# A change to a kernel

A Trainium2 kernel in raw Bass. Each change is traced through the code before it is run; then its result is given, and at the end why.

## The inputs

From the reference program:

~~~python
D_MODEL = 2048
BATCH = 1
SEQ = 512
DEPTH = 1
HEAD_DIM = 64
N_Q_HEADS = 16
N_KV_HEADS = 2
GROUP = N_Q_HEADS // N_KV_HEADS
WINDOW = 128
BLOCK = 128
ROT_DIM = HEAD_DIM // 4
ROPE_THETA = 500000.0
Q_W = N_Q_HEADS * HEAD_DIM
KV_W = N_KV_HEADS * HEAD_DIM
SSM_W = D_MODEL // 2
SSM_GC = 16
SSM_G = SSM_W // SSM_GC
SSM_P = 64
D_FF = 4 * D_MODEL
MIX_W = Q_W + SSM_W
IN_W = Q_W + 2 * KV_W + SSM_W + 2 * D_MODEL
EPS = 1e-6
kernel_name = "hybrid_swa_sink_s5_gated_block"
_drawn_inputs = setup_inputs
def setup_inputs(seed: int = 0) -> dict:
    key = jax.random.key(seed)
    ks = jax.random.split(key, 24)
    f32 = jnp.float32
    nrm = lambda k, shp, s: jax.random.normal(k, shp, f32) * s
    x = jax.random.normal(ks[0], (BATCH, SEQ, D_MODEL), f32)
    gain = lambda k: 1.0 + nrm(k, (DEPTH, D_MODEL), 0.02)
    n_idx = jnp.arange(SSM_P, dtype=f32)
    lam_re = -0.5 + nrm(ks[9], (DEPTH, SSM_G, SSM_P), 0.01)
    lam_im = jnp.pi * n_idx[None, None, :] + nrm(ks[10], (DEPTH, SSM_G, SSM_P), 0.01)
    log_dt = jax.random.uniform(ks[11], (DEPTH, SSM_G), f32, math.log(1e-3), math.log(1e-1))
    return {
        "x": x,
        "norm_mix_pre": gain(ks[1]),
        "norm_mix_post": gain(ks[2]),
        "norm_mlp_pre": gain(ks[3]),
        "norm_mlp_post": gain(ks[4]),
        "w_in": nrm(ks[5], (DEPTH, D_MODEL, IN_W), D_MODEL ** -0.5),
        "sinks": nrm(ks[6], (DEPTH, N_Q_HEADS), 0.5),
        "lam_re": lam_re,
        "lam_im": lam_im,
        "log_dt": log_dt,
        "b_re": nrm(ks[12], (DEPTH, SSM_G, SSM_P, SSM_GC), (2 * SSM_GC) ** -0.5),
        "b_im": nrm(ks[13], (DEPTH, SSM_G, SSM_P, SSM_GC), (2 * SSM_GC) ** -0.5),
        "c_re": nrm(ks[14], (DEPTH, SSM_G, SSM_GC, SSM_P), (2 * SSM_P) ** -0.5),
        "c_im": nrm(ks[15], (DEPTH, SSM_G, SSM_GC, SSM_P), (2 * SSM_P) ** -0.5),
        "d_skip": nrm(ks[16], (DEPTH, SSM_G, SSM_GC), 1.0),
        "w_glu": nrm(ks[17], (DEPTH, SSM_W, 2 * SSM_W), SSM_W ** -0.5),
        "w_branch": nrm(ks[18], (DEPTH, MIX_W, D_MODEL), (MIX_W // 2) ** -0.5),
        "w_out": nrm(ks[19], (DEPTH, D_MODEL, D_MODEL), D_MODEL ** -0.5),
        "w_up": nrm(ks[20], (DEPTH, D_MODEL, D_FF), D_MODEL ** -0.5),
        "w_down": nrm(ks[21], (DEPTH, D_FF, D_MODEL), D_FF ** -0.5),
    }
def setup_inputs(seed=0):
    import zlib
    import numpy as np
    out = dict(_drawn_inputs(seed))
    spreads = {}
    factors = {'norm_mix_pre': 2.876,
     'norm_mix_post': 3.72,
     'norm_mlp_pre': 14.307,
     'norm_mlp_post': 52.522,
     'sinks': 6.081,
     'lam_re': 200.0,
     'lam_im': 38.0,
     'log_dt': 39.944,
     'b_re': 52.896,
     'b_im': 52.96,
     'c_re': 52.76,
     'c_im': 53.168}
    for name, (base, spread) in spreads.items():
        noise = np.random.default_rng([zlib.crc32(name.encode()), seed]).standard_normal(out[name].shape)
        drawn = base * np.exp(spread * noise) if base else spread * noise
        out[name] = __import__('jax').numpy.asarray(drawn.astype(out[name].dtype))
    for name, factor in factors.items():
        out[name] = (out[name] * factor).astype(out[name].dtype)
    return out
~~~

## The kernel

This version passes the check below. Parts that the changes do not touch are left out, as marked.

~~~python
from contextlib import ExitStack
import numpy as np
import concourse.bass as bass
from concourse import mybir
F32 = mybir.dt.float32
F32R = mybir.dt.float32r
I32 = mybir.dt.int32
ALU = mybir.AluOpType
ACT = mybir.ActivationFunctionType
AX = mybir.AxisListType.X
P = 128
T = 512
D = 2048
FF = 4 * D
HEAD = 64
N_Q, N_KV = 16, 2
SSM_W, SSM_G, SSM_C, SSM_S = 1024, 64, 16, 64
ROT, THETA = 16, 500000.0
EPS = 1e-6
KT = D // P
CT = SSM_W // P
ST = SSM_G * SSM_S // P
NW = SSM_S * CT
RING = 4
EJ = 8
QC = T // 2
LC = QC // 2
N_SSM0, SSM_PER = 37, 7
NPOW = 9
TT_N = T // P
U_Q, U_U, U_GATE = 0, 20, 36
U_GLU, U_BR, U_OUT, U_UP = 100, 116, 148, 180
N_GROUP = FF // 512
# ... lines 34 to 40 stand in the diff
WIN = 192
LOG2E = 1.4426950408889634
LN2_HI, LN2_LO = 0.693359375, -2.12194440e-4
MAGIC = 12582912.0
EXP_COEF = [1 / 5040., 1 / 720., 1 / 120., 1 / 24., 1 / 6., 0.5, 1.0]
TWO_PI = (6.28125, 0.00193500518798828125, 3.0199159819e-7)
PI_SAFE = 3.1415925
class Count:
    def __init__(self, sem):
        self.sem, self.n, self.turn, self.per = sem, 0, None, 0
    def value(self):
        return self.n if self.turn is None else self.turn * self.per + self.n
    def enter(self, turn, first, per):
        self.turn, self.per, self.at = turn, per, self.n
        self.n -= first * per
    def leave(self, first, end):
        done = self.n + first * self.per - self.at
        assert done == self.per, f"{self.sem}: {done} a turn, {self.per} given"
        self.n = self.at + (end - first) * self.per
        self.turn, self.per = None, 0
# ... lines 61 to 66 stand in the diff
    base = (nc.sbuf_base + 31) // 32 * 32
    def at(name, shape, kib, dt=F32):
        return nc.alloc_sbuf_tensor_at(name, [P] + shape, dt, offset=base + int(kib * 1024))
    RAW = at("w_raw", [RING, 4, 256], 0)
    WH = at("w_hi", [RING, 4, 256], 16, F32R)
    WL = at("w_lo", [RING, 4, 256], 32, F32R)
    HH = at("h_hi", [KT, T], 48, F32R)
    HL = at("h_lo", [KT, T], 80, F32R)
    YH = at("y_hi", [CT, T], 144, F32R)
    YL = at("y_lo", [CT, T], 160, F32R)
    OSH = at("o_ssm_hi", [CT, T], 80, F32R)
    OSL = at("o_ssm_lo", [CT, T], 96, F32R)
    ML = at("m_lo", [KT, T], 144, F32R)
    XT = at("x", [KT, T], 112)
    U = at("u", [CT, T], 112)
    Q = at("q", [8, T], 128)
    MH = at("m_hi", [KT, T], 112, F32R)
    NPB = 12
    PB = at("probs", [NPB, 2, 256], 144)
    PTB = at("probs_t", [2, 2, 4, P], 168)
    ROPE = at("rope", [2, T], 168)
    KV = at("kv_raw", [2, T], 172)
# ... lines 89 to 107 left out
    CST = [at(f"c_stage{k}", [2, 4, 2, 32], kib) for k, kib in enumerate((188.75, 202.5))]
    E = [at(f"rotation{k}", [4, 2, LC], kib) for k, kib in enumerate((191, 170.125))]
    PT = [at("rotation_tmp0", [2 * T // 2], 202.5), at("rotation_tmp1", [T], 164.125)]
    UHL = at("u_hi_lo", [2, T], 174.125, F32R)
    V = at("states", [2, 4, 2, QC + 2], 144)
    M0 = at("prod_cos", [2, QC], 160.125)
    M1 = at("prod_sin", [2, QC], 162.125)
    GS = at("gate_stage", [2, T], 178.125)
    BW = [at(f"b_weights{k}", [2, 2, 2, P], kib) for k, kib in enumerate((195, 166.125))]
    OAH = at("o_attn_hi", [CT, T], 48, F32R)
    OAL = at("o_attn_lo", [CT, T], 64, F32R)
    SG = at("glu_gate", [T], 176)
    OT = at("glu_out", [T], 178)
    GA = at("gate_attn", [2, T], 180)
    GB = at("gate_ssm", [2, T], 184)
    TA = at("branch_attn", [2, T], 188)
    TB = at("branch_sum", [2, T], 192)
    Z = at("mixed", [TT_N, D], 80)
    HL2 = at("h2_lo", [2, KT, 2 * P], 80, F32R)
    HH2 = at("h2_hi", [2, KT, 2 * P], 48, F32R)
    HH2F = at("x1_squares_unused", [D], 152)
    JUNK = at("squares_unused", [TT_N, T], 72)
# ... lines 130 to 135 stand in the diff
    WHD = [at(f"wd_hi{k}", [4, T], kib, F32R) for k, kib in enumerate((16, 24, 64))]
    WLD = [at(f"wd_lo{k}", [4, T], kib, F32R) for k, kib in enumerate((32, 40, 191))]
    ACC = at("mlp_acc", [2, 7, 2, T], 48)
    AF = [at(f"a_first_group{k}", [4, 2, 256], kib) for k, kib in enumerate((112, 120, 128, 136, 168, 104))]
    AS = [at(f"a_second_group{k}", [3, 2, 256], kib) for k, kib in enumerate((144, 150, 156, 162, 176, 182))]
    PLAIN = [at(f"wd_plain{k}", [4, T], kib) for k, kib in enumerate((128, 136, 168, 104))]
    X1F = [at(f"x1_back{t}", [D], kib) for t, kib in enumerate((144, 152, 160, 176))]
    G3 = at("gain_row_last", [D], 0)
    JUNK2 = at("final_squares_unused", [2, T], 8)
    DG = at("rstd_diagonal", [TT_N, P], 192)
    RSTD = at("rstd", [T], 199)
    IDENT = at("ident", [P], 201)
    ONES = at("ones", [P], 202)
    RSTD2 = at("rstd_mlp", [T], 202.5)
    G1C = at("gain_row", [T], 204.5)
    SSQ = at("row_square_sums", [TT_N, 4], 206.5)
    ROW = at("row_scalars", [8, TT_N], 206.5625)
    PW = at("powers", [NPOW, 2, ST], 204.5)
    MAG = at("decay_squared", [ST], 206.75)
    GAIN = at("gain", [4, KT], 206.875)
    COLS = at("cols", [32], 207.125)
# ... lines 157 to 164 left out
    with ExitStack() as ctx:
        main = ctx.enter_context(nc.psum_tensor("main", [P, 4, T], F32))
        side = ctx.enter_context(nc.psum_tensor("side", [P, 4, T], F32))
        def sem(name):
            return ctx.enter_context(nc.semaphore(name))
        raw_landed = [sem(f"raw_landed{s}") for s in range(RING)]
        hi_ready, lo_ready, unit_done = sem("hi_ready"), sem("lo_ready"), sem("unit_done")
# ... lines 172 to 194 left out
            sem("c_done"), sem("y_read"), sem("y_ready"))
        c_landed, bs_landed, gate_ready, gate_stored = (
            [sem("c_landed0"), sem("c_landed1")], sem("bs_landed"), sem("gate_ready"), sem("gate_stored"))
        rot_ready, pool_step, start_ready = sem("rot_ready"), sem("pool_step"), sem("start_ready")
        coef_ready, coef_turned, rows_ready, coef_stored, coef_landed = (
            sem("coef_ready"), sem("coef_turned"), sem("rows_ready"), sem("coef_stored"), sem("coef_landed"))
        ca_ready, bst_ready, cb_done, cbt_ready = (
            sem("ca_ready"), sem("bst_ready"), sem("cb_done"), sem("cbt_ready"))
        yh_ready, yl_ready, oah_ready, oal_ready = (
            sem("yh_ready"), sem("yl_ready"), sem("oah_ready"), sem("oal_ready"))
        sig_ready, osh_ready, osl_ready = sem("sig_ready"), sem("osh_ready"), sem("osl_ready")
        ga_landed, gb_landed, br_ready, mh_ready, ml_ready = (
            sem("ga_landed"), sem("gb_landed"), sem("br_ready"), sem("mh_ready"), sem("ml_ready"))
        sq_ready, row_done, row_std, x1_ready, x1_stored = (
            sem("sq_ready"), sem("row_done"), sem("row_std"), sem("x1_ready"), [sem(f"x1_stored{t}") for t in range(TT_N)])
        xr_landed, g1_landed, g3_landed = (
            [sem(f"xr_landed{t}") for t in range(TT_N)], sem("g1_landed"), sem("g3_landed"))
        turned, h2h_ready, h2l_ready, row_mixed = (
            sem("turned"), sem("h2h_ready"), sem("h2l_ready"), sem("row_mixed"))
        x1sq_ready, diag_ready, spread_done, rstd2_ready = (
            sem("x1sq_ready"), sem("diag_ready"), sem("spread_done"), sem("rstd2_ready"))
# ... lines 216 to 224 stand in the diff
        x1_back, out_ready, out_stored = sem("x1_back"), sem("out_ready"), sem("out_stored")
        dve_step = sem("dve_step")
        def x1_count(t, k):
            whole = t + 1 if t % 2 == 0 else t + k // 4 + 1
            return whole + 3 * (t // 2)
        def out_banks(i):
            return main if i % 2 else side
        S11, S12, S21, S22, S4, S5, S7 = range(7)
        FIRST = ((0, 3, S21), (1, 2, S5), (2, 1, S22), (3, 0, S12))
        SECOND = ((0, 2, S4), (1, 1, S7), (2, 0, S11))
        def is_first(s):
            return PASSES[s // PER][2]
        def column_of(s):
            return PASSES[s // PER][1]
        def pair_of(s):
            return PASSES[s // PER][0] * PER + s % PER
        def products_of(s):
            return FIRST if is_first(s) else SECOND
        def opens(s):
            p = s // PER
            return p == 0 or PASSES[p - 1][1:] != PASSES[p][1:]
        def closes(s):
            p = s // PER
            return s % PER == PER - 1 and (p + 1 == len(PASSES) or PASSES[p + 1][1:] != PASSES[p][1:])
        first_at, n_done, n_closed = [], [], 0
        for s in range(N_SET):
            first_at.append(n_closed)
            n_done.append(2 * sum(not closes(x) for x in range(s)))
            n_closed += len(products_of(s)) if closes(s) else 0
        N_PROD, N_DONE = n_closed, 2 * sum(not closes(x) for x in range(N_SET))
        def first_product(s):
            return first_at[s]
        def is_fresh(s):
            return PASSES.index(next(p for p in PASSES if p[1:] == PASSES[s // PER][1:])) in (s // PER, s // PER - 1) and s < 5 * PER
# ... lines 259 to 265 stand in the diff
        raw_sets = [s for s in range(N_SET) if is_first(s) or not is_early(s)]
        def third_of(s):
            return seconds.index(s)
        def raw_of(s):
            return raw_sets.index(s)
        def used(s, half):
            if s >= N_SET:
                return wd_done, N_DONE + 2 * (s - N_SET) + half + 1
            if closes(s):
                return prod_done, first_product(s) + (2 if half == 0 else len(products_of(s)))
            return wd_done, n_done[s] + half + 1
        def weights_of(s):
            return slice(0, 3) if is_first(s) else slice(1, 4)
        def set_buffer(s):
            return (s % 2, s % 2, s % 2, s % 2, 2, 0)[max(0, s - N_SET + 2)] if s >= N_SET else s % 2
        def pair_sums(s):
            raw = RAWD[raw_of(s) % 3]
            return TS[s % 2], raw, raw[:, slice(1, 3) if is_first(s) else slice(0, 2)]
        def set_part(s, half):
            if s >= N_SET:
                return PLAIN[s - N_SET][:, 2 * half:2 * half + 2]
            if half == (1 if is_first(s) else 0):
                return TS[s % 2][:]
            return RAWD[raw_of(s) % 3][:, 1:3] if is_first(s) else T3[third_of(s) % 2][:].unsqueeze(1)
        def part_ops(s, half):
            return slice(2 * half, 2 * half + (1 if half and s < N_SET and not is_first(s) else 2))
# ... lines 292 to 316 left out
        def _(sp):
            for h, landed in enumerate((first_raw, raw_landed[0])):
                sp.dma_start(RAW[:, 0, 2 * h:2 * h + 2],
                             wstream[0].rearrange("p (k m) -> p k m", k=4)[:, 2 * h:2 * h + 2]).then_inc(landed, 16)
            for k in (2, 3):
                sp.dma_start(XT[:, k], xT[k]).then_inc(x_first[k], 16)
            for n in range(1, RING):
                if n >= 2:
                    sp.wait_ge(*x_pair(n))
                sp.dma_start(RAW[:, n], wstream[n].rearrange("p (k m) -> p k m", k=4)).then_inc(raw_landed[n], 16)
            with sp.Fori(1, N_UNIT // RING) as i:
                for s in range(RING):
                    sp.wait_ge(lo_ready, (i - 1) * RING + s + 1)
                    sp.dma_start(RAW[:, s], wstream[i * RING + s].rearrange("p (k m) -> p k m", k=4)
                                 ).then_inc(raw_landed[s], 16)
            for n, s in enumerate(raw_sets):
                if n == 0:
                    sp.wait_ge(lo_ready, N_UNIT - 4)
                elif n < 3:
                    sp.wait_ge(lo_ready, N_UNIT - 3 + n)
                else:
                    x = raw_sets[n - 3]
                    if not is_early(x):
                        sp.wait_ge(wd_sum, summed.index(x) + 1)
                    if is_first(x):
                        sp.wait_ge(wd_lo, 2 * x + 1)
                    else:
                        sp.wait_ge(wd_third, thirds.index(x) + 1)
                if n == PER:
                    sp.wait_ge(a_stored, 16 * N_PAIR)
                    sp.wait_ge(unit_done, N_UNIT)
                    for kk in (4, 5):
                        sp.dma_start(AF[kk][:], a_dram[kk][:, 0:4]).then_inc(ax_landed[kk], 16)
                if n == PER + 3:
                    for kk in (4, 5):
                        sp.dma_start(AS[kk][:], a_dram[kk][:, 4:7]).then_inc(ay_landed[kk], 16)
                r, w = slice(1 if is_early(s) else 0, 3), weights_of(s)
                sp.dma_start(RAWD[n % 3][:, r], wdown[column_of(s), pair_of(s)][:, w.start + r.start:w.stop]
# ... lines 355 to 361 stand in the diff
                sp.dma_start(X1F[t][:], x1_dram[t]).then_inc(x1_back, 16)
            n = 0
            for t, parts in enumerate((1, 1, 1, 2)):
                for cb in range(2):
                    x = (first_rows, scaled_rows)[cb](t)
                    for c in range(parts):
                        n += 1
                        sp.wait_ge(out_ready, n)
                        r = slice(c * (2 // parts), (c + 1) * (2 // parts))
                        sp.dma_start(out[t][:, cb * 1024 + r.start * T:cb * 1024 + r.stop * T].rearrange("p (n c) -> p n c", c=T),
                                     x[:, r]).then_inc(out_stored, 16)
            sp.wait_ge(out_stored, 16 * n)
        @block.gpsimd
        def _(pool):
            nc.gpsimd.memset(ONES[:], 1.0).then_inc(ones_set, 1)
            for k in range(3):
                pool.dma_start(tmp[k][:], params[k]).then_inc(par_landed, 16)
            for r in range(2, KT // 2):
                if r < 5:
                    pool.wait_ge(x_first[r - 1], 16)
                else:
# ... lines 383 to 396 left out
            for q in range(4):
                for g in range(2):
                    r = 32 * q + 16 * g
                    pool.dma_start(CW[r:r + 16].rearrange("p k (c s) -> p k c s", c=CT),
                                   coef_dram[:, :, q, g].unsqueeze(0).to_broadcast([16, 4, CT, SSM_S])
# ... lines 402 to 407 left out
            ptt = nc.gpsimd.tensor_tensor
            def rotation(c):
# ... lines 410 to 414 left out
                while n < LC:
                    k = n.bit_length()
                    pr, pi = (PW[:, k, x, tiles].unsqueeze(2).unsqueeze(3).to_broadcast([P, 4, 2, n]) for x in range(2))
                    by_sin = PT[min(c, 1)][:, 0:8 * n].rearrange("p (q r j) -> p q r j", q=4, r=2)
                    ptt(rot[:, :, :, n:2 * n], rot[:, :, :, 0:n], pr, ALU.mult)
                    plink(ptt(by_sin, rot[:, :, :, 0:n], pi, ALU.mult))
                    ptt(rot[:, :, 0, n:2 * n], rot[:, :, 0, n:2 * n], by_sin[:, :, 1], ALU.subtract)
                    ins = ptt(rot[:, :, 1, n:2 * n], rot[:, :, 1, n:2 * n], by_sin[:, :, 0], ALU.add)
# ... lines 423 to 437 left out
            def coef(k, c, width):
                x = AST[:, k, 4 * c:4 * c + 4]
                if width == 1:
                    return x.unsqueeze(2).to_broadcast([P, 4, 32])
                return x.unsqueeze(2).unsqueeze(3).to_broadcast([P, 4, 2, 32])
            def c_by_a(c):
# ... lines 444 to 446 left out
                ptt(ca, raw, coef(2, c, 2), ALU.mult)
                plink(ptt(t, raw, coef(3, c, 2), ALU.mult))
                ptt(ca[:, :, 0], ca[:, :, 0], t[:, :, 1], ALU.subtract)
                ptt(ca[:, :, 1], ca[:, :, 1], t[:, :, 0], ALU.add).then_inc(ca_ready, 1)
                pool.wait_ge(ca_ready, c + 1)
            def b_by_state(c):
# ... lines 453 to 456 left out
                ptt(BS[:, :, 0], BSR[:, :, 0], coef(0, c, 1), ALU.mult)
                ptt(BS[:, :, 1], BSR[:, :, 1], coef(4, c, 1), ALU.mult)
                plink(ptt(t, BSR[:], coef(1, c, 2), ALU.mult))
                ptt(BS[:, :, 0], BS[:, :, 0], t[:, :, 1], ALU.subtract)
                ptt(BS[:, :, 1], BS[:, :, 1], t[:, :, 0], ALU.subtract).then_inc(bst_ready, 1)
# ... lines 462 to 487 left out
            def load_gain(b):
                pool.dma_start(G1C[:], gain_rows[0:1, b * T:b * T + T].to_broadcast([P, T])).then_inc(g1_landed, 16)
            def load_x(t):
                pool.dma_start(XR[t][:], x_rows[t]).then_inc(xr_landed[t], 16)
            load_gain(0)
            for t in range(3):
                load_x(t)
            for b in range(1, 4):
                pool.wait_ge(bank_read, B_OUT + b)
                load_gain(b)
            pool.wait_ge(unit_done, U_OUT + 28)
            load_x(3)
            def block_sums(k):
                pool.wait_ge(a_ready, k + 1)
                ptt(OPS[:, 4:6], OPS[:, 1:3], OPS[:, 0:1].to_broadcast([P, 2, 256]), ALU.subtract)
                ptt(OPS[:, 6], OPS[:, 1], OPS[:, 3], ALU.subtract)
                ptt(OPS[:, 7:9], OPS[:, 0:3:2], OPS[:, 3:4].to_broadcast([P, 2, 256]), ALU.subtract).then_inc(sums_ready, 1)
            def store_blocks(k, n):
                pool.wait_ge(ops_lo, k + 1)
                pool.dma_start(a_dram[k][:, 0:n], STG[:, 0:n].bitcast(F32)).then_inc(a_stored, 16)
            def third_sum(s):
                n = third_of(s)
                raw = RAWD[raw_of(s) % 3]
                pool.wait_ge(wd_landed[raw_of(s) % 3], 16 * (raw_of(s) // 3 + 1))
# ... lines 512 to 517 stand in the diff
                x = ACC[:, 0, i]
# ... lines 519 to 529 stand in the diff
        @block.scalar
        def _(act):
            def hi(n, s, turns):
                act.wait_ge(raw_landed[s], turns * 16 + 16)
                if not isinstance(n, int) or n >= RING:
                    act.wait_ge(unit_done, n - (RING - 1))
                nc.scalar.activation(WH[:, s], RAW[:, s], ACT.Copy).then_inc(hi_ready, 1)
            def unit(n0, j, i=0, per=0):
                hi(i * per + (n0 + j), (n0 + j) % RING, i * (per // RING) + (n0 + j) // RING)
            act.dma_start(GAIN[:], gains.rearrange("p (a k) -> p a k", a=4)).then_inc(small_landed, 16)
            for k in range(2):
                act.dma_start(XT[:, k], xT[k]).then_inc(x_first[k], 16)
            def h_hi(ks):
                for k in ks:
                    if k < 4:
                        act.wait_ge(x_first[k], 16)
                    elif k % 2 == 0:
                        act.wait_ge(*x_pair(k // 2))
                    nc.scalar.activation(HH[:, k], XT[:, k], ACT.Copy, scale=GAIN[:, 0, k:k + 1]).then_inc(xh_ready, 1)
            def x_square(n):
                if n >= 2:
                    act.wait_ge(xsum_step, 1)
# ... lines 552 to 556 left out
            act.wait_ge(raw_landed[0], 16)
# ... lines 558 to 809 left out
            def plain_hi(k):
                act.wait_ge(a_ready, k + 1)
                if k >= 1:
                    act.wait_ge(a_stored, 16 * k)
                if k < N_PAIR - 2:
                    nc.scalar.activation(STG[:, 0:7:6, 0], OPS[:, 0:4:3], ACT.Copy).then_inc(ops_hi, 1)
                else:
                    nc.scalar.activation(STG[:, 0:4, 0], OPS[:, 0:4], ACT.Copy).then_inc(ops_hi, 1)
            def sums_hi(k):
                if k < N_PAIR - 2:
                    act.wait_ge(sums_ready, k + 1)
                    nc.scalar.activation(STG[:, 1:6, 0], OPS[:, 4:9], ACT.Copy).then_inc(ops_hi, 1)
            def load_first(k):
                act.wait_ge(a_stored, 16 * (k + 1))
                act.dma_start(AF[k % PER][:], a_dram[k][:, 0:4]).then_inc(ax_landed[k % PER], 16)
            def load_second(k):
                act.wait_ge(a_stored, 16 * (k + 1))
                act.dma_start(AS[k % PER][:], a_dram[k][:, 4:7]).then_inc(ay_landed[k % PER], 16)
            plain_hi(0)
            for h in range(1, N_GROUP):
                for j in range(8):
                    unit(U_UP + 8 * h, j)
                    if h == 1 and j == 0:
                        sums_hi(0)
                    if j in (1, 5):
# ... lines 835 to 841 stand in the diff
                if s < 2:
                    act.wait_ge(unit_done, N_UNIT - 3 + 2 * s + half)
                elif s == N_SET + 2:
                    act.wait_ge(block_ready, 8)
                elif s == N_SET + 3:
                    act.wait_ge(*used(N_SET, half))
# ... lines 848 to 858 stand in the diff
            down_hi(0, 0)
            down_hi(0, 1)
            down_hi(1, 0)
            down_hi(1, 1)
            plain_hi(N_PAIR - 1)
            def first_copy(s, j):
                k = first_product(s) + j
                act.wait_ge(prod_done, k + 1)
                nc.scalar.activation(ACC[:, column_of(s), products_of(s)[j][2]], prod_banks(k), ACT.Copy
                                     ).then_inc(prod_read, 1)
            for s in range(N_SET + 2):
                n = len(products_of(s)) if s < N_SET and closes(s) and is_fresh(s) else 0
                for half, js in enumerate((range(0, min(2, n)), range(2, n))):
                    for j in js:
                        first_copy(s, j)
                    down_hi(s + 2, half)
                if s < N_SET and s // (2 * PER) % 2 == 1:
                    k = (s // (4 * PER) + 1) * PER + s % PER
                    if is_first(s) and k < N_PAIR:
                        load_first(k)
                    elif not is_first(s) and k < N_PAIR - 2:
                        load_second(k)
# ... lines 881 to 907 left out
        def _(v):
# ... lines 909 to 917 left out
            def lo(n, s):
                v.wait_ge(hi_ready, n + 1)
                tt(WL[:, s], RAW[:, s], WH[:, s].bitcast(F32), ALU.subtract).then_inc(lo_ready, 1)
            def unit(n0, j, i=0, per=0):
                lo(i * per + (n0 + j), (n0 + j) % RING)
            def pair(b):
                return main[:, 2 * (b % 2):2 * (b % 2) + 2]
            def both(ap):
                return ap.unsqueeze(1).to_broadcast([P, 2, T])
            def h_lo(ks):
                for k in ks:
                    v.wait_ge(xh_ready, k + 1)
                    stt(out=HL[:, k], in0=XT[:, k], scalar=GAIN[:, 0, k:k + 1],
                        in1=HH[:, k].bitcast(F32), op0=ALU.mult, op1=ALU.subtract).then_inc(xl_ready, 1)
# ... lines 932 to 983 left out
            def coefficients_end():
# ... lines 985 to 990 left out
                link(tt(A[10], A[10], A[9], ALU.subtract))
# ... lines 992 to 999 left out
            def b_bar():
# ... lines 1001 to 1008 left out
                link(tt(br, br, t1, ALU.subtract))
                link(tt(bi, bi, cr, ALU.mult))
                link_to(tt(bi, bi, t2, ALU.add), bb_ready, 1)
            def b_even():
# ... lines 1013 to 1020 left out
                tt(er, er, t1, ALU.subtract)
                link_to(tt(ei, ei, t2, ALU.add), b1_ready, 1)
            def powers(part):
                t1, t2 = A[8], A[9]
                for k in range(1, 5) if part == 1 else range(5, NPOW):
# ... lines 1026 to 1028 left out
                    tt(PW[:, k, 0], t1, t2, ALU.subtract)
                    link(stt(out=PW[:, k, 1], in0=c_, scalar=2.0, in1=s_, op0=ALU.mult, op1=ALU.mult))
            def rotation_start(part):
# ... lines 1032 to 1034 left out
                for k in (0, 1) if part == 0 else range(2, EJ.bit_length() - 1):
# ... lines 1036 to 1039 left out
                    pr = PW[:, k + 1, 0].unsqueeze(2).to_broadcast([P, ST, n])
                    pi = PW[:, k + 1, 1].unsqueeze(2).to_broadcast([P, ST, n])
                    tt(t1, er, pr, ALU.mult)
                    link(tt(t2, ei, pi, ALU.mult))
                    link(tt(E0[:, :, 0, n:2 * n], t1, t2, ALU.subtract))
# ... lines 1045 to 1077 left out
            def mask_scores(a):
# ... lines 1079 to 1083 left out
                mask = mask.unsqueeze(1).to_broadcast([P, 2, r.stop - r.start])
                return stt(out=probs(a % NPB, a // 4), in0=side[:, 0:2, r],
                           scalar=HEAD ** -0.5, in1=mask, op0=ALU.mult, op1=ALU.min).then_inc(scores_read, 1)
            def maxima(g, half):
                v.wait_ge(scores_read, 4 * g + 2 * half + 2)
                a = (4 * g + 2 * half) % NPB
                mx = MX[:, g % 2, 4 * half:4 * half + 4].rearrange("p (a h) -> p a h", a=2)
# ... lines 1091 to 1095 left out
            def maxima_done(g):
# ... lines 1097 to 1099 left out
                tt(SMK[:, g % 2], sinks, mx, ALU.subtract)
# ... lines 1101 to 1114 left out
            def b_lo(k):
                v.wait_ge(bh_ready, k + 1)
                x, e = ((BB, 1), (BE, 0))[k]
                link_to(tt(BC[:, :, 1, e], x[:], BC[:, :, 0, e].bitcast(F32), ALU.subtract), bl_ready, k + 1)
# ... lines 1119 to 1122 left out
            tt(WL[:, 0, 0:2], RAW[:, 0, 0:2], WH[:, 0, 0:2].bitcast(F32), ALU.subtract).then_inc(first_lo, 1)
# ... lines 1124 to 1126 left out
            tt(WL[:, 0, 2:4], RAW[:, 0, 2:4], WH[:, 0, 2:4].bitcast(F32), ALU.subtract).then_inc(lo_ready, 1)
# ... lines 1128 to 1180 left out
            def rotate_in(c, q):
                s = c * 4 + q
                e, x = E[c % 2], V[:, c % 2, q]
                cos_, nsin = (e[:, q, r].unsqueeze(1).to_broadcast([P, 4, LC]) for r in range(2))
# ... lines 1185 to 1197 left out
                tt(x[:, 0, 1:1 + QC], M0[:, 0], M1[:, 1], ALU.subtract)
                mark(tt(x[:, 1, 1:1 + QC], M0[:, 1], M1[:, 0], ALU.add))
            def scans(c):
                x = V[:, c % 2]
                def scan(q, r, k, first):
                    a = x[:, q, r, 1 + k * LC:1 + (k + 1) * LC]
                    m = MAG[:, 4 * c + q:4 * c + q + 1].to_broadcast([P, LC])
# ... lines 1205 to 1217 left out
                link(tt(CY[:, 5], CY[:, 2], CY[:, 3], ALU.subtract))
# ... lines 1219 to 1222 left out
            def rotate_back(c, q):
                s = c * 4 + q
                e, x = E[c % 2], V[:, c % 2, q]
                cos_, nsin = (e[:, q, r].unsqueeze(1).unsqueeze(1).to_broadcast([P, 2, 2, LC]) for r in range(2))
# ... lines 1227 to 1234 left out
                tt(x[:, 1, 1:1 + QC], M1[:, 0], M0[:, 1], ALU.subtract).then_inc(state_ready, 1)
# ... lines 1236 to 1248 left out
            def u_lo(c):
                v.wait_ge(uh_ready, c + 1)
                tt(UHL[:, 1].rearrange("p (two j) -> p two j", two=2), U[:, c].rearrange("p (j two) -> p two j", two=2),
                   UHL[:, 0].bitcast(F32).rearrange("p (two j) -> p two j", two=2), ALU.subtract).then_inc(ul_ready, 1)
            def y_lo(c):
                v.wait_ge(yh_ready, c + 1)
                tt(YL[:, c], U[:, c], YH[:, c].bitcast(F32), ALU.subtract).then_inc(yl_ready, 1)
# ... lines 1256 to 1294 left out
            def glu_lo(b):
                v.wait_ge(osh_ready, b + 1)
                link_to(tt(OSL[:, b], OT[:], OSH[:, b].bitcast(F32), ALU.subtract), osl_ready, b + 1)
            for j in range(2, 16):
# ... lines 1299 to 1305 left out
                if j in (4, 6):
                    for k in range(2 * j - 8, 2 * j - 4):
                        v.wait_ge(oah_ready, k + 1)
                        tt(OAL[:, k], Q[:, k], OAH[:, k].bitcast(F32), ALU.subtract).then_inc(oal_ready, 1)
# ... lines 1310 to 1318 left out
            def branch_lo(p):
                v.wait_ge(mh_ready, p + 1)
                t = bass.ds(p * 2, 2)
                link_to(tt(ML[:, t], TB[:], MH[:, t].bitcast(F32), ALU.subtract), ml_ready, p + 1)
# ... lines 1323 to 1374 left out
            def h2_lo(p, c):
# ... lines 1376 to 1378 left out
                for i in range(2):
                    k = 2 * c + i
                    ins = stt(out=HL2[:, p, k], in0=side[:, c % 4, 2 * i * P:2 * i * P + 2 * P],
                              scalar=GAIN[:, 2, k:k + 1], in1=HH2[:, p, k].bitcast(F32),
                              op0=ALU.mult, op1=ALU.subtract)
# ... lines 1384 to 1418 left out
            def plain_lo(k):
                if k < N_PAIR - 2:
                    v.wait_ge(ops_hi, 2 * k + 1)
                    tt(STG[:, 0:7:6, 1], OPS[:, 0:4:3], STG[:, 0:7:6, 0].bitcast(F32), ALU.subtract)
                else:
                    v.wait_ge(ops_hi, N_PAIR - 1 + k)
                    link_to(tt(STG[:, 0:4, 1], OPS[:, 0:4], STG[:, 0:4, 0].bitcast(F32), ALU.subtract), ops_lo, k + 1)
            def sums_lo(k):
                if k < N_PAIR - 2:
                    v.wait_ge(ops_hi, 2 * k + 2)
                    link_to(tt(STG[:, 1:6, 1], OPS[:, 4:9], STG[:, 1:6, 0].bitcast(F32), ALU.subtract), ops_lo, k + 1)
# ... lines 1430 to 1453 left out
            def two_sums(s):
                o, raw, pair_ = pair_sums(s)
                one = raw[:, 0:1] if is_first(s) else raw[:, 2:3]
                v.wait_ge(wd_landed[raw_of(s) % 3], 16 * (raw_of(s) // 3 + 1))
                if s >= 2:
                    v.wait_ge(wd_lo, 2 * s - 2)
                elif s == 1:
                    v.wait_ge(lo_ready, N_UNIT)
                tt(o[:], one.to_broadcast([P, 2, T]), pair_, ALU.add).then_inc(wd_sum, 1)
            def down_lo(s, half):
                v.wait_ge(wd_hi, 2 * s + half + 1)
                r, b = part_ops(s, half), set_buffer(s)
                tt(WLD[b][:, r], set_part(s, half), WHD[b][:, r].bitcast(F32), ALU.subtract).then_inc(wd_lo, 1)
            def gather(s, j):
                k, slot = first_product(s) + j, products_of(s)[j][2]
                o = ACC[:, column_of(s), slot]
# ... lines 1470 to 1472 left out
            COMBINE = ((S22, S12, ALU.add), (S22, S21, ALU.subtract), (S12, S5, ALU.add), (S22, S11, ALU.add),
                       (S21, S4, ALU.add), (S11, S4, ALU.add), (S11, S7, ALU.add), (S11, S5, ALU.subtract))
            def combine(cb, i):
                o, y, op = COMBINE[i]
                x = ACC[:, cb]
                v.wait_ge(prod_read, N_PROD - (7 if cb == 0 else 0) - (3 if i < 3 else 0))
                if i:
                    v.wait_ge(block_ready, 8 * cb + i)
                tt(x[:, o], x[:, o], x[:, y], op).then_inc(block_ready, 1)
            if not is_early(0):
                two_sums(0)
            down_lo(0, 0)
            if not is_early(1):
# ... lines 1486 to 1488 left out
            if not is_early(2):
                two_sums(2)
            up(N_PAIR - 1)
            down_lo(1, 1)
            plain_lo(N_PAIR - 1)
            for s in range(N_SET):
                if s + 3 < N_SET and not is_early(s + 3):
                    two_sums(s + 3)
                n = len(products_of(s)) if closes(s) and not is_fresh(s) else 0
                for half, js in enumerate((range(0, min(n, 2)), range(2, n))):
                    for j in js:
                        gather(s, j)
                    down_lo(s + 2, half)
                p, kk = s // PER - (len(PASSES) - 4), s % PER
                if p in (1, 3) and kk < 3:
                    combine(p // 2, kk)
                if p == 2 and kk < 5:
                    combine(0, 3 + kk)
            for half in range(2):
                down_lo(N_SET + 2, half)
            for i in range(3, 8):
                combine(1, i)
            for half in range(2):
                down_lo(N_SET + 3, half)
# ... lines 1513 to 1524 left out
            def rows_out(t, cb, r=slice(0, 2)):
                x = (first_rows, scaled_rows)[cb](t)[:, r]
                y = X1F[t][:, cb * 1024 + r.start * T:cb * 1024 + r.stop * T].rearrange("p (n c) -> p n c", c=T)
# ... lines 1528 to 1556 left out
            for cb in range(2):
                for c in range(2):
                    rows_out(t, cb, slice(c, c + 1))
        @block.tensor
        def _(pe):
            mm = nc.tensor.matmul
            def product(n, s, banks, m0, xh, xl, k0, first, last, between=None, ready=None, halves=False):
                if halves:
                    pe.wait_ge(first_lo, 1)
                else:
                    pe.wait_ge(lo_ready, n + 1)
                for k in range(4):
                    if halves and k == 2:
                        pe.wait_ge(lo_ready, n + 1)
# ... lines 1571 to 1606 left out
            def attention(slot, k):
                for g in group_of(slot, N_SLOT0 + 3) if k == 0 else ():
# ... lines 1609 to 1616 left out
                    else:
                        for h in range(2):
# ... lines 1619 to 1623 left out
                            for b, d in enumerate(heads):
                                mm(outs[b], wide[b][:, d], PTB[:, b, 0, :, q], start=True, stop=False)
                            for b, d in enumerate(heads):
# ... lines 1627 to 1676 left out
            def bu(c):
# ... lines 1678 to 1689 left out
                for r in range(2):
                    for e in range(2):
                        for k, (wp, up_) in enumerate(((0, 0), (1, 0), (0, 1))):
# ... lines 1693 to 1697 left out
            def cb(c):
# ... lines 1699 to 1724 left out
            for n in range(U_GATE, U_GLU):
# ... lines 1726 to 1731 left out
                for c in ssm_at(n, 4):
                    cb(c)
# ... lines 1734 to 1757 left out
            def product_rows(n, s, banks, xh, xl, k0, first, last):
                pe.wait_ge(lo_ready, n + 1)
# ... lines 1760 to 1798 left out
            for t in range(TT_N):
                for j in range(4):
                    if t == 0:
                        pe.wait_ge(lo_ready, n0 + j + 1)
# ... lines 1803 to 1807 left out
                    elif j == 3:
# ... lines 1809 to 1812 left out
            def half_product(p, j):
                pe.wait_ge(lo_ready, U_UP + j + 1)
# ... lines 1815 to 1835 left out
            for h in range(N_GROUP):
                for j in range(4 if h == 0 else 0, 8):
                    if h == 0 and j == 4:
                        pe.wait_ge(bank_read, B_UP)
                    elif j % 4 == 0:
# ... lines 1841 to 1851 left out
            def down_product(s, j, o):
                kk = s % PER
                op, a, _ = products_of(s)[j]
                x = (AF if is_first(s) else AS)[kk].bitcast(F32R)
                for q in range(2):
                    ins = down_mm(o[:, q], x, a, slice(q * P, q * P + P), WHD[s % 2][:, op], WLD[s % 2][:, op],
                                  kk == 0 and opens(s), closes(s))
                return ins
            for s in range(N_SET):
                n = len(products_of(s))
                for j in range(n):
                    k = first_product(s) + j
                    if j in (0, 2):
                        pe.wait_ge(wd_lo, 2 * s + j // 2 + 1)
                    if j == 0 and s // PER % 4 < 2:
                        pe.wait_ge((ax_landed if is_first(s) else ay_landed)[s % PER], 16 * (s // (4 * PER) + 1))
                    if s % PER == 0 and opens(s) and k >= 4:
                        pe.wait_ge(prod_read, k - 3)
                    elif s % PER == 0 and opens(s) and k >= 2:
# ... lines 1871 to 1874 left out
                    elif j in (1, n - 1):
# ... lines 1876 to 1881 left out
            s = N_SET
            pe.wait_ge(ax_landed[0], 16 * (N_ROUND + 1))
            for kh in range(2):
                pe.wait_ge(wd_lo, 2 * s + kh + 1)
# ... lines 1886 to 1891 left out
            pe.wait_ge(ax_landed[1], 16 * (N_ROUND + 1))
            pe.wait_ge(wd_lo, 2 * s + 4)
# ... lines 1894 to 1898 left out
            pe.wait_ge(wd_lo, 2 * s + 8)
            for t in range(TT_N):
                for n in range(2):
                    if n == 0:
                        pe.wait_ge(prod_read, N_PROD + t + 1)
                    for kk in range(2):
                        for kh in range(2):
                            ins = plain(s + 2 + kk, kh, 2 * (t // 2) + n, t % 2, plain_banks(t)[:, n],
                                        kk + kh == 0, kk + kh == 2)
# ... lines 1908 to 1921 left out
def stream(w_in, w_glu, w_branch, w_out, w_up):
# ... lines 1923 to 1938 left out
    assert len(g) == N_UNIT
    return np.stack(g)
def down_sets(w):
    t = w.reshape(N_PAIR, 2, P, 2, 2, T)
# ... lines 1943 to 1946 left out
def shape_constants():
    half = ROT // 2
    inv = np.float32(THETA) ** (-np.arange(half, dtype=np.float32) * np.float32(2.0) / np.float32(ROT))
    ang = np.arange(T, dtype=np.float32)[None, :] * inv[:, None].astype(np.float32)
    cos, sin = np.ones((P, T), np.float32), np.zeros((P, T), np.float32)
    for h in (0, HEAD):
        for d in range(half):
            for e in (d, d + half):
# ... lines 1955 to 1966 left out
def padded_c(re, im):
    out = np.zeros((CT, 2, SSM_S, 4, 2, 2, SSM_C), np.float32)
    for r, c in enumerate((re, im)):
# ... lines 1970 to 1973 left out
def b_by_states(re, im):
    out = np.zeros((CT, 2, SSM_S, 4, 2, 2, SSM_C), np.float32)
    for r, b in enumerate((re, im)):
# ... lines 1977 to 1980 left out
def kernel(**inputs):
# ... lines 1982 to 1990 left out
    arrays = {
        "wstream": stream(one["w_in"], one["w_glu"], one["w_branch"], one["w_out"], one["w_up"]),
        "wdown": down_sets(one["w_down"]),
# ... lines 1994 to 2008 left out
    args = [nc.dram_tensor(k, v.shape, mybir.dt.from_np(v.dtype), kind="ExternalInput").ap()
            for k, v in arrays.items()]
    out = nc.dram_tensor("out_t", (TT_N, P, D), F32, kind="ExternalOutput").ap()
# ... lines 2012 to 2014 left out
~~~

## The check

Each version is built for the chip and then run in the instruction-level simulator with its race detector on. The run must end, and the outputs must be finite and agree with the reference within bounds. A version can fail by a data race, a semaphore race, a deadlock, NaN or inf, wrong values, a read of memory that it has not written, or a refusal by the build. The simulator fills memory that was never written with NaN and refuses most reads of bytes that still belong to an earlier tile. The race detector takes semaphore waits and drains, with what follows from them, as order. Queue order serves between TensorE's matmuls and transposes, except in the row-tile case below; on another engine it does not order a compute instruction's write after an earlier compute instruction's read, whatever the distance. It also counts as data races, when nothing orders them, two engines on one PSUM bank and 32-partition quadrant, reads included; two matmuls from different row tiles of one tiling mode into one bank and quadrant; and two Pool instructions in which different Q7 cores both read or both write the same 16 partitions, the cores being counted from each operand's start partition. A wait on an engine's compute instruction covers its earlier compute instructions. Most reads of SBUF or PSUM bytes last written under another tensor's name are refused, padding included.

## Change 1, to the kernel above

~~~diff
--- before.py
+++ after.py
@@ -34,7 +34,9 @@
 N_UNIT = U_UP + 8 * N_GROUP
 N_PAIR = FF // 256
 N_ROUND, PER, N_SET = 5, 6, 120
-PASSES = [(r,) + p for r in range(N_ROUND) for p in ((0, True), (0, False), (1, True), (1, False))[::-1 if r % 2 else 1]]
+PASSES = [(r,) + p for r in range(N_ROUND) for p in ((0, True), (0, False), (1, True), (1, False))]
+EARLY = [(0, 0, k) for k in range(3)] + [(r, cb, 3) for r in range(4) for cb in range(2) if r + cb]
+EARLY += [(1, 0, 0), (2, 0, 0)] + [(4, cb, k) for cb in range(2) for k in range(PER)]
 B_GATE, B_GLU, B_BR, B_OUT, B_UP = 9, 25, 33, 49, 53
 B_END = B_UP + N_PAIR
 N_SLOT0 = 24
@@ -61,6 +63,7 @@
 def build(nc, wstream, wdown, xT, x_rows, gains, gain_rows, params, b_rows, b_state, c_pad, consts, cols, out):
     gate_dram = nc.dram_tensor("gate_scratch", [16, P, 2 * T], F32, kind="Internal").ap()
     a_dram = nc.dram_tensor("a_scratch", [N_PAIR, P, 7, 2, 256], F32, kind="Internal").ap()
+    sums_dram = nc.dram_tensor("weight_sums", [len(EARLY), P, 5, T], F32, kind="Internal").ap()
     x1_dram = nc.dram_tensor("x1_scratch", [TT_N, P, D], F32, kind="Internal").ap()
     b_dram = nc.dram_tensor("b_scratch", [P, CT, 2, 2, 2, SSM_S], F32, kind="Internal").ap()
     coef_dram = nc.dram_tensor("coef_scratch", [4, CT, 4, 2, SSM_S], F32, kind="Internal").ap()
@@ -130,6 +133,8 @@
     XR = [at(f"x_rows{t}", [D], kib) for t, kib in enumerate((176, 184, 192, 112))]
     OPS = at("a_blocks", [9, 256], 168)
     STG = at("a_blocks_hi_lo", [7, 2, 256], 177, F32R)
+    SRAW = [at(f"early_raw{k}", [4, T], kib) for k, kib in enumerate((112, 120))]
+    SSUM = [at(f"early_sums{k}", [5, T], kib) for k, kib in enumerate((128, 138))]
     RAWD = [at(f"wd_raw{k}", [3, T], kib) for k, kib in enumerate((191, 0, 6))]
     TS = [at(f"wd_sums{k}", [2, T], kib) for k, kib in enumerate((197, 12))]
     T3 = [at(f"wd_third{k}", [T], kib) for k, kib in enumerate((204.5, 188))]
@@ -216,9 +221,12 @@
         a_ready, sums_ready, ops_hi, ops_lo, a_stored = (
             sem("a_ready"), sem("sums_ready"), sem("ops_hi"), sem("ops_lo"), sem("a_stored"))
         ax_landed, ay_landed = [sem(f"ax_landed{k}") for k in range(PER)], [sem(f"ay_landed{k}") for k in range(PER)]
-        wd_landed, plain_landed = [sem(f"wd_landed{k}") for k in range(3)], [sem(f"plain_landed{k}") for k in range(4)]
+        wd_landed = [sem(f"wd_landed{k}") for k in range(3)]
         wd_sum, wd_third, wd_hi, wd_lo, wd_done = (
             sem("wd_sum"), sem("wd_third"), sem("wd_hi"), sem("wd_lo"), sem("wd_done"))
+        early_landed, early_stored = (
+            [sem("early_landed0"), sem("early_landed1")], [sem("early_stored0"), sem("early_stored1")])
+        early_ready = sem("early_ready")
         prod_done, prod_read, block_ready = sem("prod_done"), sem("prod_read"), sem("block_ready")
         tail_done, row_sum, fsq_ready, scaled, fb_ready, fstd_ready = (
             sem("tail_done"), sem("row_sum"), sem("fsq_ready"), sem("scaled"), sem("fb_ready"), sem("fstd_ready"))
@@ -259,7 +267,7 @@
         def prod_banks(k):
             return (side if k % 4 < 2 else main)[:, 2 * (k % 2):2 * (k % 2) + 2]
         def is_early(s):
-            return False
+            return (PASSES[s // PER][0], column_of(s), s % PER) in EARLY
         seconds = [s for s in range(N_SET) if not is_first(s)]
         summed = [s for s in range(N_SET) if not is_early(s)]
         thirds = [s for s in seconds if not is_early(s)]
@@ -355,7 +363,7 @@
                              ).then_inc(wd_landed[n % 3], 16)
             sp.wait_ge(prod_done, N_PROD - 3)
             for s in range(4):
-                sp.dma_start(PLAIN[s][:], wdown[s // 2, N_PAIR - 2 + s % 2]).then_inc(plain_landed[s], 16)
+                sp.dma_start(PLAIN[s][:], wdown[s // 2, N_PAIR - 2 + s % 2]).then_inc(raw_landed[s], 16)
             sp.wait_ge(prod_done, N_PROD)
             sp.dma_start(G3[:], gain_rows[1:2].to_broadcast([P, D])).then_inc(g3_landed, 16)
             for t in range(TT_N):
@@ -512,6 +520,35 @@
                 if n >= 2:
                     pool.wait_ge(wd_lo, 2 * seconds[n - 2] + 2)
                 ptt(T3[n % 2][:], raw[:, 0], raw[:, 1], ALU.subtract).then_inc(wd_third, 1)
+            def load_sums(s):
+                u = EARLY.index((PASSES[s // PER][0], column_of(s), s % PER))
+                if s == 1:
+                    pool.wait_ge(lo_ready, N_UNIT)
+                elif s >= 2:
+                    pool.wait_ge(wd_lo, 2 * s - 2)
+                pool.dma_start(TS[s % 2][:], sums_dram[u][:, 0:2] if is_first(s) else sums_dram[u][:, 2:4]
+                               ).then_inc(early_landed[s % 2], 16)
+                if not is_first(s):
+                    n = third_of(s)
+                    if n >= 2:
+                        pool.wait_ge(wd_lo, 2 * seconds[n - 2] + 2)
+                    pool.dma_start(T3[n % 2][:], sums_dram[u][:, 4]).then_inc(early_stored[n % 2], 16)
+            def early_load(n):
+                r, cb, kk = EARLY[n]
+                if n >= 2:
+                    pool.wait_ge(early_ready, n - 1)
+                pool.dma_start(SRAW[n % 2][:], wdown[cb, r * PER + kk]).then_inc(early_landed[n % 2], 16)
+            def early_sums(n):
+                b12, b11, b21, o = SRAW[n % 2][:, 0:1], SRAW[n % 2][:, 1:3], SRAW[n % 2][:, 3:4], SSUM[n % 2]
+                pool.wait_ge(early_landed[n % 2], 16 * (n // 2 + 1))
+                if n >= 2:
+                    pool.wait_ge(early_stored[n % 2], 16 * (n // 2))
+                ptt(o[:, 0:2], b12.to_broadcast([P, 2, T]), b11, ALU.add)
+                ptt(o[:, 2:4], b21.to_broadcast([P, 2, T]), b11, ALU.add)
+                ptt(o[:, 4], SRAW[n % 2][:, 1], SRAW[n % 2][:, 2], ALU.subtract).then_inc(early_ready, 1)
+            def early_store(n):
+                pool.wait_ge(early_ready, n + 1)
+                pool.dma_start(sums_dram[n], SSUM[n % 2][:]).then_inc(early_stored[n % 2], 16)
             def by_gain(i):
                 pool.wait_ge(fsq_ready, 2 * i + 2)
                 pool.wait_ge(g3_landed, 16)
@@ -519,11 +556,23 @@
                 ptt(x, x, G3[:, i % 2 * T:i % 2 * T + T].unsqueeze(1).to_broadcast([P, 2, T]), ALU.mult).then_inc(scaled, 1)
             for k in range(N_PAIR - 2):
                 block_sums(k)
+                if k == 0:
+                    early_load(0)
+                    early_load(1)
+                if 1 <= k <= len(EARLY):
+                    early_sums(k - 1)
+                    early_store(k - 1)
+                    if k + 1 < len(EARLY):
+                        early_load(k + 1)
                 store_blocks(k, 7)
             for k in range(N_PAIR - 2, N_PAIR):
                 store_blocks(k, 4)
+            for b in range(2):
+                pool.wait_ge(early_stored[b], 16 * ((len(EARLY) + 1 - b) // 2))
             for s in range(N_SET):
-                if not is_first(s):
+                if is_early(s):
+                    load_sums(s)
+                elif not is_first(s):
                     third_sum(s)
             for i in range(4):
                 by_gain(i)
@@ -835,7 +884,10 @@
                         plain_hi(2 * h - 1 + j // 4)
                     if j in (2, 6):
                         sums_hi(2 * h - 1 + j // 4)
-                    if h == 4 and j >= 4:
+                    if h == 14 and j == 4:
+                        for b in range(2):
+                            act.wait_ge(early_stored[b], 16 * ((len(EARLY) + 1 - b) // 2))
+                    if h == 14 and j >= 4:
                         load_first(j - 4)
                         load_second(j - 4)
             def down_hi(s, half):
@@ -848,11 +900,16 @@
                 else:
                     act.wait_ge(*used(s - 2, half))
                 if s >= N_SET:
-                    act.wait_ge(plain_landed[s - N_SET], 16)
+                    act.wait_ge(raw_landed[s - N_SET], 16 * (N_UNIT // RING + 1))
+                elif half == (1 if is_first(s) else 0) and is_early(s):
+                    act.wait_ge(early_landed[s % 2], 16 * len(EARLY) // 2 + 16 * sum(is_early(x) for x in range(s % 2, s + 1, 2)))
                 elif half == (1 if is_first(s) else 0):
                     act.wait_ge(wd_sum, summed.index(s) + 1)
                 elif half == 0:
                     act.wait_ge(wd_landed[raw_of(s) % 3], 16 * (raw_of(s) // 3 + 1))
+                elif is_early(s):
+                    n = third_of(s)
+                    act.wait_ge(early_stored[n % 2], 16 * len(EARLY) // 2 + 16 * sum(is_early(seconds[x]) for x in range(n % 2, n + 1, 2)))
                 else:
                     act.wait_ge(wd_third, thirds.index(s) + 1)
                 nc.scalar.activation(WHD[set_buffer(s)][:, part_ops(s, half)], set_part(s, half), ACT.Copy).then_inc(wd_hi, 1)
~~~

### Trace

1. Hunks in order.
   - `PASSES` loses its reversal on odd rounds, and `EARLY` is added. Its length is 3 + 7 + 2 + 12 = 24.
   - The DRAM scratch `sums_dram` [24, P, 5, T] is added.
   - `SRAW` goes at 112 and 120 KiB (8 KiB each), `SSUM` at 128 and 138 KiB (10 KiB each).
   - Semaphores `plain_landed` are dropped; `early_landed`, `early_stored` (two each) and `early_ready` are added.
   - `is_early` becomes a membership test, which changes `raw_sets`, `summed` and `thirds`.
   - The `PLAIN` loads increment `raw_landed[s]`.
   - Pool gains `load_sums`, `early_load`, `early_sums`, `early_store`, and a new order around `block_sums` and `store_blocks`.
   - The Scalar queue moves the A-block loads from h == 4 to h == 14 behind `early_stored`, and `down_hi` gets new waits.

2. `PASSES`. Does removing the reversal break the opens and closes? Every pass now differs from its neighbour in `p[1:]`, so all 20 passes open and close. Per round the product counts are 4, 3, 4, 3, and `N_PROD` is 70; the counts derive from the same helpers. `is_fresh` for passes 0 to 3 gives the pass's own index; for pass 4, (0, True), the first index is 0, which is neither 4 nor 3, so it gathers. Round 4 was never reversed, so `combine` keeps its order. The reload condition `s // (2 * PER) % 2 == 1` still picks the last two passes of a round, one of each kind. This closes.

3. `PLAIN` on `raw_landed[s]`. `N_UNIT` is 180 + 128 = 308, so each ring slot receives 77 landings. For s = 0 the first half goes to `first_raw` and the second half to `raw_landed[0]`, so its count is 77 too. `act.wait_ge(raw_landed[s - N_SET], 16 * (N_UNIT // RING + 1))` asks for 78 × 16, which only the `PLAIN` load can supply. Closed by that arithmetic.

4. Early ring on Pool. `early_load(0)` and `early_load(1)` follow `block_sums(0)`, hence `a_ready` ≥ 1. At k = 1, `early_sums(0)` waits `early_landed[0]` 16; `early_load(2)` waits `early_ready` 1, so its buffer has been read. In the middle, n = 12 waits `early_landed[0]` 16 × 7 and `early_stored[0]` 16 × 6. The last, n = 23 at k = 24, waits `early_landed[1]` 16 × 12. At k = 23 the guard `k + 1 < len(EARLY)` is false, so no load 24 is issued. Totals: 192 on each `early_landed` and 192 on each `early_stored`. The operands are SBUF and elementwise on Pool, with matching shapes [P, 2, T] and [P, T]. `SRAW[0]` lies on the old `XR[3]` at 112; what orders the last x1 store there stands in left-out lines, so nothing is concluded.

5. Does the h == 14 wait on the Scalar queue stall Pool? `for b in range(2): act.wait_ge(early_stored[b], ...)` wants 192 each, that is, through k = 24 on Pool. By h = 14, j = 4 the Scalar queue has issued `plain_hi(27)` and `sums_hi(27)` is still to come; it has passed `sums_hi(26)`. Pool at k = 24 needs `a_ready` 25 and, before it, `ops_lo` 24, both supplied by work already queued. `SRAW` and `SSUM` are therefore free before `AF[0..3]` and `AS[0..3]` land over them. This closes.

6. `raw_sets`. All 60 first sets plus 60 − 24 = 36 seconds make 96. n = 0..5 are s = 0..5; n = 6 is s = 9, since sets 6, 7, 8 are early. At n = 6 the queue waits on set 3 exactly as before, so `AF[4]` and `AF[5]` are not delayed past set 4's need. At n = 9 it waits on `wd_sum` and `wd_third` of set 9, which need `wd_lo` 16, that is set 7, before `AS[4]` is loaded for set 10. No cycle there. For an early first set, release by `wd_lo` 2x + 1 covers the only readers of rows 1:3.

7. First `load_sums`. Set 0 is (0, column 0, 0), which is in `EARLY`. `down_hi(0, 1)` takes the branch `half == (1 if is_first(s) else 0) and is_early(s)` and waits `early_landed[0]` ≥ 16 × 24 // 2 + 16 × 1 = 208. The early loads bring the semaphore to 192. The remaining 16 come from `load_sums(0)`, whose `pool.dma_start(TS[s % 2][:], ...)` increments `early_landed[s % 2]`.

8. When does Pool reach `load_sums(0)`? The order is: the loop to k = 29, then `for k in range(N_PAIR - 2, N_PAIR): store_blocks(k, 4)`, then the `early_stored` waits, then `for s in range(N_SET)`. `store_blocks(31, 4)` begins with `pool.wait_ge(ops_lo, k + 1)`, that is, 32.

9. Who supplies `ops_lo` 32? `plain_lo(31)` on the Vector queue, which waits `ops_hi` ≥ `N_PAIR - 1 + k` = 62. Counting `ops_hi`: pairs 0 to 29 give two each, 60; pair 30 gives 61; pair 31 gives 62. The 62nd increment is only in `plain_hi(N_PAIR - 1)`.

10. Where is `plain_hi(31)`? On the Scalar queue: `down_hi(0, 0)`, `down_hi(0, 1)`, `down_hi(1, 0)`, `down_hi(1, 1)`, `plain_hi(N_PAIR - 1)`. It stands after `down_hi(0, 1)`. The Trainium skill, on PSUM, states that the ScalarE queue is strict FIFO, and each engine runs one instruction stream, so a blocked wait holds everything behind it.

11. Cycle: `down_hi(0, 1)` waits for 208 on `early_landed[0]`; that needs `load_sums(0)` on Pool; that stands behind `store_blocks(31, 4)` waiting `ops_lo` 32; that needs `plain_lo(31)`, hence `plain_hi(31)`, which is queued behind `down_hi(0, 1)`. Could some other line raise `early_landed[0]`? Only `early_load` and `load_sums` raise it, both printed. Could the left-out Vector lines break the cycle? They cannot move `plain_hi(31)` ahead on the Scalar queue. In the version before, `down_hi(0, 1)` waited on `wd_sum` from `two_sums(0)`, which precedes `down_lo(0, 0)` on the Vector queue and does not need Pool's `store_blocks(31, 4)`, so the same Scalar order was harmless there.

12. The rest. The `load_sums` waits on later sets mirror those of `two_sums` and `third_sum` (`wd_lo` 2s − 2 and 2·seconds[n−2] + 2). The `early_stored` thresholds in `down_hi` start from 192 and add 16 per early second of that parity, matching its increments.

13. Weighing. The deadlock in step 11 is met on every schedule, at set 0 of the down projection, and rests wholly on printed lines. The only rival is the unseen ordering of the old x1 store against `SRAW[0]`, which is merely open. The forecast is that Scalar, Vector and Pool stop waiting on one another and the run never ends.

Verdict before the run: it deadlocks (chance of passing: 4 in 100).

### Result

The version deadlocked.

~~~text
DeadlockException: Deadlock detected!
simulate(): machine quiescent with 10 timeline(s) still parked — deadlock:
  Core 0: DVE waits for ACT, ACT waits for PL, PL waits for DVE.
  The program has branches, so an instruction said to be still to come may never run.
  Core 0: DVE is stuck at I-6922 (TensorTensor, kernel.py:1523): wd_hi (Sem234) is 1 and must be >= 2. ACT I-3387 (Activation, kernel.py:915) would add 1, but ACT is stuck at it; 246 more instructions would add to it.
  Core 0: ACT is stuck at I-3387 (Activation, kernel.py:915): early_landed0 (Sem237) is 192 and must be >= 208. PL I-1403 (DMACopy, kernel.py:529) would add 16, but comes 2 instructions after I-1400, where PL is stuck; 19 more instructions would add to it.
  Core 0: PL is stuck at I-1400 (DMACopy, kernel.py:515): ops_lo (Sem215) is 31 and must be >= 32. DVE I-6933 (TensorTensor, kernel.py:1482) would add 1, but comes 6 instructions after I-6922, where DVE is stuck.
  Core 0: SP is stuck at I-259 (DMACopy, kernel.py:362): wd_lo (Sem235) is 1 and must be >= 3. DVE I-6922 (TensorTensor, kernel.py:1523) would add 1, but DVE is stuck at it; 246 more instructions would add to it.
  Core 0: PE is stuck at I-16296 (EventSemaph
~~~

## Trying a fix

Step 11 found this cycle: `early_landed0` is 192 of 208, `ops_lo` 31 of 32. `load_sums(0)` must precede `store_blocks(31, 4)`. So must `load_sums(1)`, since `down_hi(1, 1)` also precedes `plain_hi(N_PAIR - 1)`. The `early_stored` waits move ahead of both.

~~~diff
--- before.py
+++ after.py
@@ -566,9 +566,11 @@
                         early_load(k + 1)
                 store_blocks(k, 7)
-            for k in range(N_PAIR - 2, N_PAIR):
-                store_blocks(k, 4)
+            store_blocks(N_PAIR - 2, 4)
             for b in range(2):
                 pool.wait_ge(early_stored[b], 16 * ((len(EARLY) + 1 - b) // 2))
-            for s in range(N_SET):
+            load_sums(0)
+            load_sums(1)
+            store_blocks(N_PAIR - 1, 4)
+            for s in range(2, N_SET):
                 if is_early(s):
                     load_sums(s)
~~~

Both loads now wait only on `ops_lo` 31, the early stores and `lo_ready` 308, none of which needs `plain_hi(31)`. `load_sums(2)` stays behind the last store, since it needs `wd_lo` 2 and set 2 is copied after `plain_hi(31)`. The counts stay the same. The risks are an unseen user of `TS[0]`'s bytes, the open order at `SRAW[0]`, and a later fault that the deadlock hid; a pass is likelier. Chance of passing: 80 in 100.

The patched version passed the check.

The pass confirms that the cycle is gone and that the check finds no second fault behind it; it was not run on a chip. That no user of `TS[0]`'s bytes in the left-out lines is disturbed by the earlier load rests on this pass. The patch cures the fault: the waits on `early_stored` still precede the reads of `sums_dram`. The last block store now follows those waits and `lo_ready` 308 in the queue, but its `ops_lo` 32 already comes after both: before `plain_hi(31)`, Scalar waits on `early_stored` at h == 14, and `down_hi(1, 1)` needs `load_sums(1)`, which waits on `lo_ready` 308. "must precede" holds with the Scalar and Vector orders kept.

## Why change 1 failed

The rule is from the code: a wait holds all later instructions of its stream, and a semaphore rises only by its listed increments. Before the change, the sums of sets 0 and 1 came from `two_sums` on Vector, with no wait on Pool's block stores.

A chip would hang too (not run): the code's order and increments leave no way out, and the Trainium skill's page on debugging hangs lists an unsatisfiable set of semaphore waits as a cause.

The trace in hindsight. The forecast was right, and steps 7 to 11 decided it. The trace closes the cycle through `plain_hi(31)`; the message shows Vector held earlier, on `wd_hi`, by the same stuck Scalar instruction. Both blocks hold.

Step 5 is false in "`sums_hi(27)` is still to come; it has passed `sums_hi(26)`": `j in (2, 6)` issues `sums_hi(27)` at h = 14, j = 2, before j = 4. `sums_hi(28)`, at j = 6, is the next. Its conclusion stands, because Pool at k = 24 needs less.

Step 4 left open, on left-out lines, the old x1 store under `SRAW[0]`. The patched version keeps that placement and passed the check; for a chip this is not run.

To carry over. When a change moves a producer to another engine's queue, list what already stands ahead of it there, and check that none of those waits depends on work queued behind the new consumer.
